# Transformer layer with parallel attention and convolution branches and a gated FFN

A Trainium2 kernel in Tile, and a series of changes to it. Each change is traced through the code, then its result is given.

The kernel streams packed weights through three `raw` slots and splits each unit into a high and a low float32r part, the high part mostly on the scalar engine and the low part on the vector engine. TensorE sums three products of the parts in PSUM banks, first for q, k and v, then for the convolution and gate columns while attention runs beside them. `at` files each side job under a unit, and `slot(u)` issues the unit's products, the "pe" and "act" jobs, the high splits, the "first" jobs, the low splits and the "dve" jobs in that order. Mixing, `w_o`, two layer norms and a convolutional gated FFN follow. `tc.manual_schedule()` is entered for the whole body, and Tile supplies the semaphores and the slots of each tag.

## The inputs

The reference program's inputs, by name, type and shape:

~~~text
x: float32 [1, 256, 1024]
positions: int32 [1, 256]
w_in: float32 [1, 1024, 5120]
b_gate: float32 [1, 2048]
w_attn_out: float32 [1, 512, 1024]
conv_w_mix: float32 [1, 3, 512]
w_conv_out: float32 [1, 512, 1024]
w_o: float32 [1, 1024, 1024]
ln1_g: float32 [1, 1024]
ln1_b: float32 [1, 1024]
w_up: float32 [1, 1024, 5632]
conv_w_ffn: float32 [1, 3, 5632]
w_down: float32 [1, 2816, 1024]
ln2_g: float32 [1, 1024]
ln2_b: float32 [1, 1024]
~~~

## The kernel

This version passes the check below.

~~~python
import math
from contextlib import ExitStack
import concourse.bass as bass
import concourse.tile as tile
from concourse import mybir
from concourse._compat import with_exitstack
F32 = mybir.dt.float32
F32R = mybir.dt.float32r
BF16 = mybir.dt.bfloat16
I32 = mybir.dt.int32
AF = mybir.ActivationFunctionType
ALU = mybir.AluOpType
P = 128
S = 256
D = 1024
KT = D // P
H = 8
HD = 64
AW = 512
CW = 512
DFF = 2816
NP = DFF // P
ALPHA = 2.0 ** 0.25
EPS = 1e-5
SCALE = 1.0 / math.sqrt(HD)
NEG = -1e30
INV_FREQ = [1.0, 0.1939227432012558, 0.03760603070259094, 0.007292664609849453,
            0.0014142135623842478, 0.00027424818836152554, 5.318295734468848e-05,
            1.0313385246263351e-05]
TWO_PI = 6.283185307179586
PI_LO = 3.1415925
MAGIC = 12582912.0
def two_pi_parts(n, bits):
    parts, rest = [], TWO_PI
    for _ in range(n):
        e = math.floor(math.log2(rest))
        q = 2.0 ** (e - bits + 1)
        c = math.floor(rest / q) * q
        parts.append(c)
        rest -= c
    parts.append(rest)
    return parts
CHUNK = 2048
PIECES = {0: (0, 256, 768, 1280, 1792), 1: (0, 768, 1792)}
OFF_B, OFF_C, OFF_H, OFF_G = 3 * AW, 3 * AW + CW, 3 * AW + 2 * CW, 3 * AW + 3 * CW
TAIL = 8
def plan():
    chunks, units, first = [], [], {}
    def chunk(*us):
        c, off = len(chunks), 0
        chunks.append([])
        for k, n, blocks in us:
            chunks[c].append(len(units))
            units.append((c, off, k, n, blocks))
            off += k * n
        assert off <= CHUNK
    def mark(name):
        first[name] = len(units)
    def cols(w, c0):
        chunk(*[(8, P, [(w, 0, 8, c0 + u * P, c0 + (u + 1) * P)]) for u in range(2)])
    def rows(w, k):
        chunk(*[(1, D, [(w, k + u, k + u + 1, 0, D)]) for u in range(2)])
    mark("qkv")
    for k in range(KT):
        chunk((1, S, [("xT", k, k + 1, 0, S)]),
              (2, 512, [("w_in", k, k + 1, 0, 1024)]),
              (1, 512, [("w_in", k, k + 1, 1024, 1536)]))
    for pr in range(2):
        for off in (OFF_H, OFF_C, OFF_B):
            mark((off, pr))
            cols("w_in", off + pr * 256)
    for pr in range(8):
        mark(("g", pr))
        cols("w_in", OFF_G + pr * 256)
    for half in range(2):
        for nm in ("ao", "co"):
            mark((nm, half))
            chunk(*[(4, 256, [(nm, 0, 4, half * 512 + u * 256, half * 512 + u * 256 + 256)]) for u in range(2)])
    mark("wo")
    for k in range(0, 8, 2):
        rows("w_o", k)
    mark("up0")
    for half in range(2):
        chunk(*[(2, 512, [("w_up", k, k + 1, c, c + 256) for k in (4 * half + 2 * u, 4 * half + 2 * u + 1)
                          for c in (0, DFF)]) for u in range(2)])
    for c in range(1, NP // 2):
        mark(("ug", c))
        cols("w_up", c * 256)
        mark(("uv", c))
        cols("w_up", DFF + c * 256)
        d = c - 1
        if 0 <= 2 * d < NP - TAIL:
            mark(("dn", d))
            rows("w_dn", 2 * d)
    for d in range((NP - TAIL) // 2, NP // 2):
        if ("dn", d) not in first:
            mark(("dn", d))
            rows("w_dn", 2 * d)
    return chunks, units, first
def transfers(chunks, units):
    out, at = [], 0
    for c, us in enumerate(chunks):
        end = units[us[-1]][1] + units[us[-1]][2] * units[us[-1]][3]
        cuts = PIECES.get(c, (0, end))
        assert cuts[-1] == end
        out.append([])
        for a, b in zip(cuts, cuts[1:]):
            out[c].append((a, b, at))
            at += P * (b - a)
    return out
@with_exitstack
def layer_kernel(ctx: ExitStack, tc: tile.TileContext, x, wpack, cpack, ln1_g, ln1_b, ln2_g, ln2_b, out):
    nc = tc.nc
    cst = ctx.enter_context(tc.tile_pool(name="cst", bufs=1))
    big = ctx.enter_context(tc.tile_pool(name="big", bufs=1))
    wp = ctx.enter_context(tc.tile_pool(name="wp", bufs=1))
    tmp = ctx.enter_context(tc.tile_pool(name="tmp", bufs=1))
    psum = ctx.enter_context(tc.tile_pool(name="psum", bufs=4, space=bass.MemoryType.PSUM))
    single = ExitStack()
    ps_pool = single.enter_context(tc.tile_pool(name="ps", bufs=4, space=bass.MemoryType.PSUM))
    ctx.enter_context(tc.manual_schedule())
    def acc_bank(name):
        return psum.tile([P, 512], F32, tag="acc", name=name)
    def ps_bank(name):
        return ps_pool.tile([P, 512], F32, tag="ps", name=name)
    def scratch(shape, name, bufs=None, tag="scr"):
        return tmp.tile(shape, F32, tag=tag, name=name, bufs=bufs or 6)
    xr = big.tile([P, 2, D], F32, tag="x", name="xr")
    RAW_BUFS, HL_BUFS = 3, 9
    chunks, plan_units, U = plan()
    blocks = transfers(chunks, plan_units)
    units = [dict(chunk=c, off=off, shape=(k, n), h=None, l=None) for c, off, k, n, _ in plan_units]
    raws = []
    XR_CHUNK = 20
    def issue_dma(c):
        while len(raws) <= c and len(raws) < len(chunks):
            i = len(raws)
            t = wp.tile([P, CHUNK], F32, tag="raw", name=f"raw{i}", bufs=RAW_BUFS)
            raws.append(t)
            for a, b, off in blocks[i]:
                nc.sync.dma_start(t[:, a:b], wpack[off:off + P * (b - a)].rearrange("(p n) -> p n", p=P))
            if i == XR_CHUNK:
                nc.sync.dma_start(xr, x[0].rearrange("(t p) d -> p t d", p=P))
    def alloc(u, part, tag):
        k, n = units[u]["shape"]
        units[u][part] = wp.tile([P, k, n], F32R, tag=tag, name=f"{tag}{u}", bufs=HL_BUFS)
    def split_start(u):
        issue_dma(units[u]["chunk"] + RAW_BUFS - 1)
        alloc(u, "h", "wh")
        alloc(u, "l", "wl")
    def split_h(u):
        issue_dma(units[u]["chunk"] + RAW_BUFS - 1)
        alloc(u, "h", "wh")
        nc.scalar.activation(units[u]["h"], raw_of(u), AF.Copy)
    def split_l(u):
        alloc(u, "l", "wl")
        nc.vector.tensor_tensor(units[u]["l"], raw_of(u), units[u]["h"].bitcast(F32), op=ALU.subtract)
    def raw_of(u):
        un = units[u]
        k, n = un["shape"]
        return raws[un["chunk"]][:, un["off"]:un["off"] + k * n].rearrange("p (k n) -> p k n", k=k)
    def split_part(u, k0, k1, eng=None):
        un = units[u]
        hl_split(un["h"][:, k0:k1], un["l"][:, k0:k1], raw_of(u)[:, k0:k1], eng)
    def split(u, eng=None):
        if u < len(units) and units[u]["h"] is None:
            split_start(u)
            split_part(u, 0, units[u]["shape"][0], eng)
        elif u < len(units) and units[u]["l"] is None:
            split_l(u)
    def low(l, src, h):
        nc.vector.tensor_tensor(l, src, h.bitcast(F32), op=ALU.subtract)
    def hl_split(h, l, src, eng=None):
        nc.scalar.activation(h, src, AF.Copy)
        (eng or nc.vector).tensor_tensor(l, src, h.bitcast(F32), op=ALU.subtract)
    zeros = cst.tile([P, P], BF16, name="zeros")
    nc.vector.memset(zeros, 0.0)
    ident = cst.tile([P, P], F32, name="ident")
    nc.gpsimd.memset(ident, 0.0)
    nc.gpsimd.affine_select(out=ident, in_=ident, compare_op=ALU.not_equal, fill=1.0, base=0,
                            pattern=[[-1, P]], channel_multiplier=1)
    issue_dma(1)
    warm = ps_bank("warm")
    def warm_up(n):
        for i in range(n):
            nc.tensor.matmul(warm[:, 0:P], zeros, zeros, start=True, stop=True)
    warm_up(30)
    mask = cst.tile([P, 384], F32, name="mask")
    nc.gpsimd.memset(mask, 0.0)
    nc.gpsimd.affine_select(out=mask[:, 256:384], in_=mask[:, 256:384], compare_op=ALU.is_ge, fill=NEG, base=0,
                            pattern=[[-1, P]], channel_multiplier=1)
    nc.gpsimd.affine_select(out=mask[:, 0:128], in_=mask[:, 0:128], compare_op=ALU.is_ge, fill=NEG, base=0,
                            pattern=[[-1, P]], channel_multiplier=1)
    MASK = [mask[:, 0:128], mask[:, 128:384]]
    PCOL = [slice(0, 128), slice(128, 384)]
    neghalf = cst.tile([P, 1], F32, name="neghalf")
    nc.gpsimd.memset(neghalf, -0.5)
    neghalf2 = cst.tile([P, 1], F32, name="neghalf2")
    invf = cst.tile([P, 8], F32, name="invf")
    for i, f in enumerate(INV_FREQ):
        nc.gpsimd.memset(invf[:, i:i + 1], f)
    consts = cst.tile([P, 162], F32, name="consts")
    nc.sync.dma_start(consts, cpack)
    posi = consts[:, 160:162].bitcast(I32)
    xT = big.tile([P, KT, 2, S], F32R, tag="xT", name="xT")
    xh, xl = xT[:, :, 0], xT[:, :, 1]
    def w_ffn(tap, j):
        return consts[:, tap * 44 + j:tap * 44 + j + 1]
    def bias_gate(j):
        return consts[:, 132 + j:133 + j]
    def w_mix(tap, j):
        return consts[:, 148 + tap * 4 + j:149 + tap * 4 + j]
    cs = cst.tile([P, 2, 2, 8], F32, name="cs")
    RT = {}
    def rope_tables(part):
        if part == 2:
            nc.scalar.activation(cs, RT["r"], AF.Sin)
            return
        parts = two_pi_parts(6, 4)
        if part == 1:
            n, r = RT["n"], RT["r"]
            for c in parts[1:]:
                nc.vector.scalar_tensor_tensor(r, n, -c, r, op0=ALU.mult, op1=ALU.add)
            nc.vector.tensor_scalar(r[:, 0], r[:, 0], math.pi / 2, None, op0=ALU.add)
            nc.vector.tensor_scalar(r, r, PI_LO, -PI_LO, op0=ALU.min, op1=ALU.max)
            return
        posf = cst.tile([P, 2], F32, name="posf")
        nc.vector.tensor_copy(posf, posi)
        ang = cst.tile([P, 2, 8], F32, name="ang")
        nc.vector.tensor_tensor(ang, posf[:, :, None].to_broadcast([P, 2, 8]),
                                invf[:, None, :].to_broadcast([P, 2, 8]), op=ALU.mult)
        n = RT["n"] = cst.tile([P, 2, 2, 8], F32, name="nrev")
        r = RT["r"] = cst.tile([P, 2, 2, 8], F32, name="rrem")
        for f, ph in ((0, 0.25), (1, 0.0)):
            nc.vector.tensor_scalar(n[:, f], ang, 1.0 / TWO_PI, ph, op0=ALU.mult, op1=ALU.add)
        nc.vector.tensor_scalar(n, n, MAGIC, MAGIC, op0=ALU.add, op1=ALU.subtract)
        for f in range(2):
            nc.vector.scalar_tensor_tensor(r[:, f], n[:, f], -parts[0], ang, op0=ALU.mult, op1=ALU.add)
    def mm3(o, ah, al, bh, bl, start, stop):
        nc.tensor.matmul(o, ah, bh, start=start, stop=False)
        nc.tensor.matmul(o, ah, bl, start=False, stop=False)
        nc.tensor.matmul(o, al, bh, start=False, stop=stop)
    def unit_rows(u, k0, banks, ah, al, first, last, ts=(0, 1)):
        un = units[u]
        nk = un["shape"][0]
        for t in ts:
            for k in range(nk):
                mm3(banks[t], ah[:, k0 + k, t * P:(t + 1) * P], al[:, k0 + k, t * P:(t + 1) * P],
                    un["h"][:, k, :], un["l"][:, k, :], first and k == 0, last and k == nk - 1)
    def cols_wide(u, bank, b, n0=0):
        un = units[u]
        for k in range(un["h"].shape[1]):
            nc.tensor.matmul(bank, un["h"][:, k, n0:n0 + P], b[:, k].rearrange("p a s -> p (a s)"), start=k == 0, stop=False)
    def cols_narrow(u, bank, b, n0=0):
        un = units[u]
        nk = un["l"].shape[1]
        for k in range(nk):
            nc.tensor.matmul(bank[:, 0:S], un["l"][:, k, n0:n0 + P], b[:, k, 0], start=False, stop=k == nk - 1)
    def cols_pair(u, second, banks, b):
        cols_wide(u, banks[-1], b)
        if second:
            cols_narrow(u - 1, banks[0], b)
            cols_narrow(u, banks[1], b)
    LA = 4
    qk = big.tile([P, 2, 2, AW], F32, tag="rows", name="qk")
    qkT = big.tile([P, 2, KT, S], F32R, tag="b16", name="qkT")
    vpt = big.tile([P, 3584], F32R, tag="c16", name="vpt")
    vp = vpt[:, 0:2048].rearrange("p (t g n) -> p t g n", t=2, g=4)
    PT = vpt[:, 2048:3584].rearrange("p (a j n) -> p a j n", a=2, j=2)
    aT = big.tile([P, 4, 2, S], F32R, tag="d8", name="aT")
    yT = big.tile([P, 4, 2, S], F32R, tag="e8", name="yT")
    def rope(t):
        xv = qk[:, t].rearrange("p a (h d) -> p (a h) d", d=HD)[:, :, 0:16].rearrange("p h (i f) -> p h i f", i=2)
        a = scratch([P, 16, 2, 8], f"ra{t}")
        b = scratch([P, 16, 2, 8], f"rb{t}")
        co = cs[:, 0, t][:, None, None, :].to_broadcast([P, 16, 2, 8])
        si = cs[:, 1, t][:, None, None, :].to_broadcast([P, 16, 2, 8])
        nc.vector.tensor_tensor(a, xv, co, op=ALU.mult)
        nc.vector.tensor_tensor(b, xv, si, op=ALU.mult)
        nc.vector.tensor_tensor(xv[:, :, 0, :], a[:, :, 0, :], b[:, :, 1, :], op=ALU.subtract)
        nc.vector.tensor_tensor(xv[:, :, 1, :], a[:, :, 1, :], b[:, :, 0, :], op=ALU.add)
    def qk_transpose(g2):
        b = ps_bank(f"qkt{g2}")
        for gi in range(2):
            g = 2 * g2 + gi
            for t in range(2):
                nc.tensor.transpose(b[:, gi * 256 + t * P:gi * 256 + (t + 1) * P],
                                    qk[:, t, g // 4, (g % 4) * P:(g % 4 + 1) * P], ident)
        QB[g2] = b.rearrange("p (g t) -> p g t", g=2)
    QB = {}
    def qk_h(g2):
        nc.scalar.activation(qkT[:, 0, 2 * g2:2 * g2 + 2, :], QB[g2], AF.Copy)
    def qk_l(g2):
        low(qkT[:, 1, 2 * g2:2 * g2 + 2, :], QB[g2], qkT[:, 0, 2 * g2:2 * g2 + 2, :])
    SB, SM, PR = {}, {}, {}
    def scores(ps):
        for p in ps:
            SB[p] = [ps_bank(f"s{p}_{j}") for j in range(2)]
        for t in range(2):
            n = (t + 1) * P
            for p in ps:
                for a, b in ((0, 0), (0, 1), (1, 0)):
                    for j in range(2):
                        hs = slice(j * HD, (j + 1) * HD)
                        nc.tensor.matmul(SB[p][j][:, t * 256:t * 256 + n], qkT[hs, a, p, t * P:(t + 1) * P],
                                         qkT[hs, b, 4 + p, 0:n], start=a + b == 0, stop=a == 1)
    def masked(p):
        st = tmp.tile([P, 16], F32, tag="st", name=f"st{p}", bufs=4)
        if p == 2:
            SM["late"] = big.tile([P, 2, 2, 384], F32, tag="rows", name="sm23")
        sm = scratch([P, 2, 384], f"sm{p}", tag="pr", bufs=2) if p < 2 else SM["late"][:, p - 2]
        for t in range(2):
            for j in range(2):
                nc.vector.tensor_tensor_reduce(
                    out=sm[:, j, PCOL[t]], in0=SB[p][j][:, t * 256:t * 256 + P * (t + 1)], in1=MASK[t], scale=SCALE,
                    scalar=-3.0e38, op0=ALU.add, op1=ALU.max, accum_out=st[:, 2 * t + j:2 * t + j + 1])
        nc.vector.tensor_scalar(st[:, 4:8], st[:, 0:4], -1.0, None, op0=ALU.mult)
        SM[p] = (sm, st)
    def exps(p):
        sm, st = SM[p]
        for t in range(2):
            for j in range(2):
                i = 2 * t + j
                nc.scalar.activation(sm[:, j, PCOL[t]], sm[:, j, PCOL[t]], AF.Exp, bias=st[:, 4 + i:5 + i],
                                     accum_out=st[:, 8 + i:9 + i])
        PR[p] = (sm, st)
    def normalize(p):
        pr, st = PR[p]
        nc.vector.reciprocal(st[:, 12:16], st[:, 8:12])
        for t in range(2):
            for j in range(2):
                i = 2 * t + j
                nc.vector.tensor_scalar(pr[:, j, PCOL[t]], pr[:, j, PCOL[t]], st[:, 12 + i:13 + i], None, op0=ALU.mult)
    def probs_T(p):
        pr = PR[p][0]
        for j in range(2):
            b = ps_bank(f"ptp{p}_{j}")
            nc.tensor.transpose(b[:, 0:128], pr[:, j, 256:384], ident)
            nc.tensor.transpose(b[:, 128:256], pr[:, j, 0:128], ident)
            nc.tensor.transpose(b[:, 256:384], pr[:, j, 128:256], ident)
            PR[p, j] = b
    def probs_h(p, j):
        nc.scalar.activation(PT[:, 0, j], PR[p, j][:, 0:384], AF.Copy)
    def probs_l(p, j):
        low(PT[:, 1, j], PR[p, j][:, 0:384], PT[:, 0, j])
    def attend(p):
        PR[p, "o"] = [ps_bank(f"av{p}_{j}") for j in range(2)]
        for j in range(2):
            b = PR[p, "o"][j]
            js = slice(j * P, (j + 1) * P)
            nc.tensor.matmul(b, vp[:, 0, p, js], PT[:, :, j, 128:384], start=True, stop=False)
            nc.tensor.matmul(b.rearrange("p (a q) -> p a q", a=2)[:, :, 128:256], vp[:, 1, p, js], PT[:, :, j, 0:128],
                             start=False, stop=True)
    def attend_out(p):
        c = PR[p, "c"] = scratch([P, 2, S], f"ac{p}")
        for j in range(2):
            b, hs, ls = PR[p, "o"][j], slice(j * HD, (j + 1) * HD), slice((1 - j) * HD, (2 - j) * HD)
            nc.scalar.activation(c[hs, 0], b[hs, S:2 * S], AF.Copy)
            nc.scalar.activation(c[hs, 1], b[ls, 0:S], AF.Copy)
        nc.gpsimd.tensor_tensor(c[:, 0], c[:, 0], c[:, 1], op=ALU.add)
    def attend_sum(p):
        c = PR[p, "c"]
        for j in range(2):
            hs = slice(j * HD, (j + 1) * HD)
            nc.vector.tensor_tensor(c[hs, 0], PR[p, "o"][j][hs, 0:S], c[hs, 0], op=ALU.add)
    def attend_hl(p):
        hl_split(aT[:, p, 0, :], aT[:, p, 1, :], PR[p, "c"][:, 0])
    beside = {}
    def at(u, part, f, *a):
        beside.setdefault(u, {}).setdefault(part, []).append((f, a))
    done = {"h": 0, "l": 0}
    SPLIT_LAST = U["up0"]
    def slot(u, products=None):
        if products:
            products()
        mine = beside.pop(u, {})
        for f, a in mine.get("pe", []) + mine.get("act", []):
            f(*a)
        while done["h"] <= min(u + LA + 1, SPLIT_LAST):
            if units[done["h"]]["h"] is None:
                split_h(done["h"])
            done["h"] += 1
        for f, a in mine.get("first", []):
            f(*a)
        while done["l"] <= min(u + LA, SPLIT_LAST):
            if units[done["l"]]["l"] is None:
                split_l(done["l"])
            done["l"] += 1
        for f, a in mine.get("dve", []):
            f(*a)
    def evac_rows(i, banks):
        for t in range(2):
            nc.scalar.activation(qk[:, t, i, :], banks[t], AF.Copy)
    def evac_v(banks):
        for t in range(2):
            b = banks[t].rearrange("p (g j d) -> p g j d", g=4, j=2)
            o = vp[:, t].rearrange("p g (a d) -> p g a d", d=HD)
            hl_split(o[:, :, 0:4:3], o[:, :, 1:3], b)
    C0 = U[(OFF_H, 0)]
    for t in range(2):
        at(C0 + t, "dve", rope, t)
    for g2 in (0, 2, 1, 3):
        at(C0 + 2, "pe", qk_transpose, g2)
        at(C0 + 3, "act", qk_h, g2)
        at(C0 + 3, "dve", qk_l, g2)
    at(C0 + 4, "pe", scores, (0, 1))
    at(C0 + 9, "pe", scores, (2, 3))
    for p, (m, e, n, tr, av) in enumerate(((5, 6, 8, 11, 14), (7, 8, 14, 15, 18), (10, 11, 17, 18, 21), (12, 13, 20, 22, 25))):
        at(C0 + m, "dve", masked, p)
        at(C0 + e, "act", exps, p)
        at(C0 + n, "dve", normalize, p)
        at(C0 + tr, "pe", probs_T, p)
        for j in range(2):
            at(C0 + tr + 1 + j, "act", probs_h, p, j)
            at(C0 + tr + 1 + j, "dve", probs_l, p, j)
        at(C0 + av, "pe", attend, p)
        at(C0 + av + 1, "act", attend_out, p)
        at(C0 + av + 2, "dve", attend_sum, p)
        at(C0 + av + 2, "dve", attend_hl, p)
    def x_split(k):
        issue_dma(k + RAW_BUFS - 1)
        hl_split(xh[:, k, :], xl[:, k, :], raws[k][:, 0:S])
    def qkv_split(k):
        if k < KT:
            x_split(k)
            u = U["qkv"] + 3 * k + 1
            if k < 3:
                split_start(u)
                split_part(u, 0, 1)
                split_part(u, 1, 2)
            split(u)
            split(u + 1)
    def qkv_weights(k, m):
        ua, ub = (units[U["qkv"] + 3 * k + 1 + e] for e in range(2))
        return (ub["h"][:, 0, :], ub["l"][:, 0, :]) if m == 2 else (ua["h"][:, m, :], ua["l"][:, m, :])
    banks = [[acc_bank(f"{m}{t}") for t in range(2)] for m in "qk"] + [[ps_bank(f"v{t}") for t in range(2)]]
    def qkv_passes(k, m, ts, ps):
        wh, wl = qkv_weights(k, m)
        for t in ts:
            for p in ps:
                nc.tensor.matmul(banks[m][t], (xl if p == 2 else xh)[:, k, t * P:(t + 1) * P], wl if p == 1 else wh,
                                 start=k == 0 and p == 0, stop=k == KT - 1 and p == 2)
    split_start(1)
    issue_dma(RAW_BUFS - 1)
    nc.vector.tensor_copy(xh[:, 0, :], raws[0][:, 0:S])
    nc.vector.tensor_tensor(xl[:, 0, :], raws[0][:, 0:S], xh[:, 0, :].bitcast(F32), op=ALU.subtract)
    w0, wh0, wl0 = raw_of(1), units[1]["h"], units[1]["l"]
    nc.vector.tensor_copy(wh0[:, 0], w0[:, 0])
    qkv_passes(0, 0, (0, 1), (0, 2))
    nc.vector.tensor_tensor(wl0[:, 0], w0[:, 0], wh0[:, 0].bitcast(F32), op=ALU.subtract)
    qkv_passes(0, 0, (0, 1), (1,))
    split_part(1, 1, 2)
    qkv_passes(0, 1, (0, 1), (0, 2, 1))
    split(2)
    qkv_passes(0, 2, (0, 1), (0, 2, 1))
    qkv_split(1)
    qkv_split(2)
    for k in range(1, KT):
        for m in range(3):
            if k >= KT - 2 and m < 2:
                split(C0 + 2 * (k - KT + 2) + m)
            qkv_passes(k, m, (0, 1), (0, 1, 2))
            if k == KT - 1:
                if m < 2:
                    evac_rows(m, banks[m])
                else:
                    evac_v(banks[m])
        qkv_split(k + 2)
        if 2 <= k <= 4:
            rope_tables(k - 2)
    done["h"] = done["l"] = C0 + 4
    CB = {}
    def conv_sum_act(nm, pr, e):
        if e == 0:
            CB["s", nm, pr] = scratch([P, 2, S], f"c{nm}{pr}")
        nc.scalar.activation(CB["s", nm, pr][:, e], CB[nm, pr][e][:, S:2 * S], AF.Copy)
    def conv_sum_dve(nm, pr, e):
        s = CB["s", nm, pr][:, e]
        nc.vector.tensor_tensor(s, CB[nm, pr][e][:, 0:S], s, op=ALU.add)
    def conv1(pr):
        z = scratch([P, 2, S + 2], f"z{pr}", tag="z", bufs=1)
        nc.vector.memset(z[:, :, 0:2], 0.0)
        nc.vector.tensor_tensor(z[:, :, 2:S + 2], CB["s", "c", pr], CB["s", "h", pr], op=ALU.mult)
        CB["z", pr] = z
    def conv2_act(pr):
        t = CB["t", pr] = scratch([P, 2, S], f"ct{pr}")
        for e in range(2):
            nc.scalar.activation(t[:, e], CB["z", pr][:, e, 2:S + 2], AF.Copy, scale=w_mix(2, 2 * pr + e))
    def conv2_dve(pr):
        z, t = CB["z", pr], CB["t", pr]
        for e in range(2):
            for tap in (1, 0):
                nc.vector.scalar_tensor_tensor(t[:, e], z[:, e, tap:S + tap], w_mix(tap, 2 * pr + e), t[:, e],
                                               op0=ALU.mult, op1=ALU.add)
    def conv3(pr):
        t = CB["t", pr]
        nc.vector.tensor_tensor(t, CB["s", "b", pr], t, op=ALU.mult)
    def conv4_act(pr):
        nc.scalar.activation(yT[:, 2 * pr:2 * pr + 2, 0, :], CB["t", pr], AF.Copy)
    def conv4_dve(pr):
        low(yT[:, 2 * pr:2 * pr + 2, 1, :], CB["t", pr], yT[:, 2 * pr:2 * pr + 2, 0, :])
    for pr, (c1, c2, c3, c4) in enumerate(((6, 9, 11, 13), (14, 16, 18, 20))):
        at(C0 + c1, "dve", conv1, pr)
        at(C0 + c2, "act", conv2_act, pr)
        at(C0 + c2, "dve", conv2_dve, pr)
        at(C0 + c3, "dve", conv3, pr)
        at(C0 + c4, "act", conv4_act, pr)
        at(C0 + c4, "dve", conv4_dve, pr)
        for nm, off in (("h", OFF_H), ("c", OFF_C), ("b", OFF_B)):
            for e in range(2):
                at(U[(off, pr)] + e + 2, "act", conv_sum_act, nm, pr, e)
                at(U[(off, pr)] + e + 2, "dve", conv_sum_dve, nm, pr, e)
    GB = {}
    gates = None
    def gate_sum_act(j):
        g = GB["s", j] = scratch([P, S], f"gs{j}", tag="gs", bufs=3)
        nc.scalar.activation(g, GB[j][:, S:2 * S], AF.Copy)
    def gate_sum_dve(j):
        g = GB["s", j]
        nc.vector.tensor_tensor(g, GB.pop(j)[:, 0:S], g, op=ALU.add)
    def gate(j):
        nc.scalar.activation(gates[:, j % 8, j // 8, :], GB.pop(("s", j)), AF.Sigmoid, bias=bias_gate(j))
    for j in range(16):
        u = U[("g", 0)] + j
        at(max(u + 3, C0 + 17), "act", gate, j)
        at(u + 2, "act", gate_sum_act, j)
        at(u + 2, "dve", gate_sum_dve, j)
    def two_units(u, names):
        banks = []
        for e in range(2):
            banks.append(acc_bank(names[e]))
            slot(u + e, lambda: cols_pair(u + e, e == 1, banks, xT))
        return banks
    for pr in range(2):
        for nm, off in (("h", OFF_H), ("c", OFF_C), ("b", OFF_B)):
            CB[nm, pr] = two_units(U[(off, pr)], [f"{nm}{pr}{e}" for e in range(2)])
    for j in range(0, 16, 2):
        if j == 2:
            gates = big.tile([P, 8, 2, S], F32, tag="b16", name="gates")
        GB[j], GB[j + 1] = two_units(U[("g", 0)] + j, [f"g{j + e}" for e in range(2)])
    mT = big.tile([P, 2, KT, S], F32R, tag="c16", name="mT")
    single.close()
    pairs = ctx.enter_context(tc.tile_pool(name="pairs", bufs=2, space=bass.MemoryType.PSUM))
    def ps_pair(name):
        return pairs.tile([P, 2, 512], F32, tag="pair", name=name)
    M = {}
    def mix_act(i):
        t = M["t", i] = scratch([P, 2, S], f"m{i}")
        nc.scalar.activation(t, M[i][:, :, S:2 * S], AF.Copy)
    def mix_sum(i):
        t = M["t", i]
        nc.vector.tensor_tensor(t, M.pop(i)[:, :, 0:S], t, op=ALU.add)
    def mix_dve(i):
        t = M["t", i]
        nc.vector.tensor_tensor(t, gates[:, i], t, op=ALU.mult)
        nc.gpsimd.tensor_tensor(t[:, 0], t[:, 0], t[:, 1], op=ALU.add)
    def mix_h(i):
        nc.scalar.activation(mT[:, 0, i, :], M["t", i][:, 0], AF.Copy)
    def mix_l(i):
        low(mT[:, 1, i, :], M.pop(("t", i))[:, 0], mT[:, 0, i, :])
    Y0 = U[("ao", 0)]
    def mixed(i):
        M[i] = ps_pair(f"y{i}")
        half, e, n0 = i // 4, i // 2 % 2, i % 2 * P
        parts = [(U[("co", half)] + e, M[i][:, 1], yT, n0), (U[("ao", half)] + e, M[i][:, 0], aT, n0)]
        if i == 0:
            for part in parts:
                cols_wide(*part)
                cols_narrow(*part)
        else:
            for f in (cols_wide, cols_narrow):
                for part in parts:
                    f(*part)
    for i in range(8):
        at(Y0 + i + 1, "act", mix_act, i)
        at(Y0 + i + 1, "first" if i else "dve", mix_sum, i)
        at(Y0 + i + 1, "dve", mix_dve, i)
    for i in range(8):
        at(Y0 + i + 2, "act", mix_h, i)
        at(Y0 + i + 2, "dve", mix_l, i)
    for i in range(8):
        slot(Y0 + i, lambda: mixed(i))
    ln1 = big.tile([P, 2, D], F32, tag="d8", name="ln1")
    for i, g in enumerate((ln1_g, ln1_b)):
        nc.gpsimd.dma_start(ln1[:, i, :], bass.AP(tensor=g.tensor, offset=g.offset, ap=[[0, P], [1, D]]))
    def norm_stats(r, stats, pieces):
        mv = tmp.tile([P, 4], F32, tag="mv", name="mv", bufs=4)
        nc.vector.bn_aggr(mv[:, 0:2], stats[:, 0:pieces, :])
        nc.gpsimd.tensor_tensor(mv[:, 3:4], mv[:, 1:2], neghalf, op=ALU.pow)
        return mv
    def norm_apply(o, r, mv, g, b):
        nc.vector.scalar_tensor_tensor(o, r, mv[:, 0:1], g, op0=ALU.subtract, op1=ALU.mult)
        nc.vector.scalar_tensor_tensor(o, o, mv[:, 3:4], b, op0=ALU.mult, op1=ALU.add)
    def norm_second(r, mv, ln, cs):
        nc.vector.scalar_tensor_tensor(r[:, cs], r[:, cs], mv[:, 3:4], ln[:, 1, cs], op0=ALU.mult, op1=ALU.add)
    def norm_first(r, mv, ln, cs):
        nc.vector.scalar_tensor_tensor(r[:, cs], r[:, cs], mv[:, 0:1], ln[:, 0, cs], op0=ALU.subtract, op1=ALU.mult)
    x1 = big.tile([P, 2, D], F32, tag="rows", name="x1")
    x1T = big.tile([P, KT, 2, S], F32R, tag="xT", name="x1T")
    def with_eps(stats):
        nc.vector.tensor_scalar(stats[:, 0, 2:3], stats[:, 0, 2:3], EPS * D, None, op0=ALU.add)
    def residual(t, nh, bank, res, r, stats, piece, c0, c1):
        nc.vector.scalar_tensor_tensor(r[:, c0:c1], res[:, t, c0:c1], ALPHA, bank[:, c0 - nh * 512:c1 - nh * 512],
                                       op0=ALU.mult, op1=ALU.add)
        nc.vector.bn_stats(stats[:, piece, :], r[:, c0:c1])
        if piece == 0:
            with_eps(stats)
    def norm1(t, r, stats):
        mv = norm_stats(r, stats, 2)
        for c in range(2):
            cc = slice(c * 512, (c + 1) * 512)
            norm_apply(x1[:, t, cc], r[:, cc], mv, ln1[:, 0, cc], ln1[:, 1, cc])
    def wo_rows(k, t, banks, nhs=(0, 1)):
        un = units[U["wo"] + k]
        for nh in nhs:
            mm3(banks[nh], mT[:, 0, k, t * P:(t + 1) * P], mT[:, 1, k, t * P:(t + 1) * P],
                un["h"][:, 0, nh * 512:(nh + 1) * 512], un["l"][:, 0, nh * 512:(nh + 1) * 512], k == 0, k == 7)
    r1 = [xr[:, t] for t in range(2)]
    st1 = [tmp.tile([P, 4, 6], F32, tag="stats", name=f"stats{t}", bufs=2) for t in range(2)]
    banks = [acc_bank(f"o0{nh}") for nh in range(2)]
    for k in range(8):
        slot(U["wo"] + k, lambda: wo_rows(k, 0, banks))
    for nh in range(2):
        residual(0, nh, banks[nh], xr, r1[0], st1[0], nh, nh * 512, nh * 512 + 512)
    norm1(0, r1[0], st1[0])
    nc.scalar.activation(neghalf2, neghalf, AF.Silu)
    banks = [acc_bank(f"o1{nh}") for nh in range(2)]
    for k in range(4):
        wo_rows(k, 1, banks)
        if k < 3:
            split(U["up0"] + 1 + k)
    for k in range(4, 8):
        wo_rows(k, 1, banks, (0,))
    def x1_transpose(t, cs=(0, 1)):
        for c in cs:
            b = acc_bank(f"x1t{t}{c}")
            for j in range(4):
                nc.tensor.transpose(b[:, j * P:(j + 1) * P], x1[:, t, (4 * c + j) * P:(4 * c + j + 1) * P], ident)
            hl_split(x1T[:, 4 * c:4 * c + 4, 0, t * P:(t + 1) * P], x1T[:, 4 * c:4 * c + 4, 1, t * P:(t + 1) * P],
                     b.rearrange("p (j t) -> p j t", j=4))
    ln2 = big.tile([P, 2, D], F32, tag="e8", name="ln2")
    for i, g in enumerate((ln2_g, ln2_b)):
        nc.gpsimd.dma_start(ln2[:, i, :], bass.AP(tensor=g.tensor, offset=g.offset, ap=[[0, P], [1, D]]))
    FT = {}
    PB = {}
    def f_tile(i):
        g = i // 8
        if g not in FT:
            FT[g] = big.tile([P, 8, 2, S], F32R, tag=("b16", "c16", "b16")[g], name=f"f{g}")
        return FT[g][:, i % 8]
    def ffn0_act(i):
        PB["b", i] = scratch([P, 2, S], f"fb{i}")
        nc.scalar.activation(PB["b", i], PB[i][:, :, S:2 * S], AF.Copy)
    def ffn0_dve(i):
        both = PB.pop(("b", i))
        nc.vector.tensor_tensor(both, PB[i][:, :, 0:S], both, op=ALU.add)
        PB[i] = both.rearrange("p a t -> p (a t)")
    def ffn1_act(i):
        PB["c", i] = [scratch([P, S], f"fc{i}_{a}", tag="fc", bufs=4) for a in range(2)]
        for a, j in ((0, i), (1, NP + i)):
            nc.scalar.activation(PB["c", i][a], PB[i][:, a * S:(a + 1) * S], AF.Copy, scale=w_ffn(2, j))
    def ffn1_dve(i):
        pb = PB[i]
        for a, j in ((0, i), (1, NP + i)):
            c = PB["c", i][a]
            nc.vector.scalar_tensor_tensor(c[:, 1:S], pb[:, a * S:a * S + S - 1], w_ffn(1, j), c[:, 1:S],
                                           op0=ALU.mult, op1=ALU.add)
            nc.vector.scalar_tensor_tensor(c[:, 2:S], pb[:, a * S:a * S + S - 2], w_ffn(0, j), c[:, 2:S],
                                           op0=ALU.mult, op1=ALU.add)
    def ffn2_act(i):
        PB["s", i] = scratch([P, S], f"fs{i}")
        nc.scalar.activation(PB["s", i], PB["c", i][0], AF.Silu)
    def ffn2_dve(i):
        PB["f", i] = scratch([P, S], f"ff{i}")
        nc.vector.tensor_tensor(PB["f", i], PB.pop(("s", i)), PB.pop(("c", i))[1], op=ALU.mult)
    def ffn3_act(i):
        nc.scalar.activation(f_tile(i)[:, 0, :], PB["f", i], AF.Copy)
    def ffn3_dve(i):
        ft = f_tile(i)
        nc.vector.tensor_tensor(ft[:, 1, :], PB.pop(("f", i)), ft[:, 0, :].bitcast(F32), op=ALU.subtract)
    FFN = ((ffn0_act, ffn0_dve), (ffn1_act, ffn1_dve), (ffn2_act, ffn2_dve), (ffn3_act, ffn3_dve))
    residual(1, 0, banks[0], xr, r1[1], st1[1], 0, 0, 512)
    x1_transpose(0)
    for k in range(4, 8):
        wo_rows(k, 1, banks, (1,))
    residual(1, 1, banks[1], xr, r1[1], st1[1], 1, 512, 1024)
    norm1(1, r1[1], st1[1])
    u0 = U["up0"]
    rows = {}
    def up0_rows(t):
        bank = acc_bank("up0_1") if t else ps_pair("up0_0")[:, 0]
        for c in range(4):
            if t == 0 and c == 3:
                x1_transpose(1, (0,))
            unit_rows(u0 + c, 2 * c, {t: bank}, x1T[:, :, 0], x1T[:, :, 1], c == 0, c == 3, ts=(t,))
        rr = scratch([P, 512], f"up0r_{t}")
        rows[t] = rr
        return bank, rr
    b0, r0 = up0_rows(0)
    x1_transpose(1, (1,))
    nc.scalar.activation(r0, b0, AF.Copy)
    for v in range(4, 8):
        split(u0 + v)
    b1, r1 = up0_rows(1)
    nc.scalar.activation(r1, b1, AF.Copy)
    for i in range(2):
        PB[i] = acc_bank(f"pb{i}")
    def up0_T(i):
        for a in range(2):
            for t in range(2):
                nc.tensor.transpose(PB[i][:, a * S + t * P:a * S + (t + 1) * P],
                                    rows[t][:, a * 256 + i * P:a * 256 + (i + 1) * P], ident)
    dacc = [[acc_bank(f"d{t}{nh}") for nh in range(2)] for t in range(2)]
    def down(i, ts=(0, 1), nhs=(0, 1)):
        un = units[U[("dn", i // 2)] + i % 2]
        ft = f_tile(i)
        for t in ts:
            for nh in nhs:
                mm3(dacc[t][nh], ft[:, 0, t * P:(t + 1) * P], ft[:, 1, t * P:(t + 1) * P],
                    un["h"][:, 0, nh * 512:(nh + 1) * 512], un["l"][:, 0, nh * 512:(nh + 1) * 512],
                    i == 0, i == NP - 1 or (t == 1 and nh == 1 and i == NP - TAIL - 1))
    def down_part(i, bank, c):
        un = units[U[("dn", i // 2)] + i % 2]
        ft = f_tile(i)
        mm3(bank[:, 0:256], ft[:, 0, P:2 * P], ft[:, 1, P:2 * P],
            un["h"][:, 0, c * 256:(c + 1) * 256], un["l"][:, 0, c * 256:(c + 1) * 256], i == NP - TAIL, i == NP - 1)
    pending = []
    def take(n):
        out = []
        for stage, i in list(pending):
            if len(out) < n and i not in [p for _, p in out]:
                out.append((stage, i))
                pending.remove((stage, i))
        return out
    seq = []
    for c in range(1, NP // 2):
        for e in range(2):
            i = 2 * c + e
            seq.append(("g", i, U[("ug", c)] + e))
            seq.append(("v", i, U[("uv", c)] + e))
            d = i - 3
            if 0 <= d < NP - TAIL:
                seq.append(("d", d, U[("dn", d // 2)] + d % 2))
    for d in range(NP - TAIL, NP):
        seq.append(("t", d, U[("dn", d // 2)] + d % 2))
    done = {"h": u0 + 8 - seq[0][2], "l": u0 + 8 - seq[0][2]}
    def slot(k, stages):
        for st, i in stages:
            FFN[st][0](i)
        la = LA if k < 20 else LA + 1
        while done["h"] < min(len(seq), k + la + 2):
            split_h(seq[done["h"]][2])
            done["h"] += 1
        while done["l"] < min(len(seq), k + la + 1):
            split_l(seq[done["l"]][2])
            done["l"] += 1
        for st, i in stages:
            FFN[st][1](i)
    tail_from = next(k for k, s in enumerate(seq) if s[0] == "t")
    for k, (kind, i, u) in enumerate(seq[:tail_from]):
        if kind == "g":
            pair, first_unit = ps_pair(f"pb{i}"), u
            cols_wide(u, pair[:, 0], x1T)
        elif kind == "v":
            cols_wide(u, pair[:, 1], x1T)
            cols_narrow(first_unit, pair[:, 0], x1T)
            cols_narrow(u, pair[:, 1], x1T)
            PB[i] = pair
        else:
            down(i)
        if k == 0:
            up0_T(0)
            up0_T(1)
            pending.extend([(st, p) for p in range(2) for st in (1, 2, 3)])
        stages = take(2 if k > 11 or len(pending) > 6 else 1)
        if kind == "v":
            stages.insert(0, (0, i))
            pending.extend([(st, i) for st in (1, 2, 3)])
        slot(k, stages)
    def finish(t):
        r = x1[:, t]
        stats = tmp.tile([P, 4, 6], F32, tag="stats", name=f"rstats{t}", bufs=2)
        if t == 0:
            for k in range(TAIL):
                down(NP - TAIL + k, (t,))
                slot(tail_from + k, take(2))
            assert not pending
            for nh in range(2):
                residual(t, nh, dacc[t][nh], x1, r, stats, nh, nh * 512, nh * 512 + 512)
        else:
            for i in range(NP - TAIL, NP):
                down(i, (t,), (0,))
            nc.vector.scalar_tensor_tensor(r[:, 512:1024], x1[:, t, 512:1024], ALPHA, dacc[t][1], op0=ALU.mult, op1=ALU.add)
            for c in range(2):
                residual(t, 0, dacc[t][0], x1, r, stats, c, c * 256, c * 256 + 256)
            for c in range(2, 4):
                bank = ps_pair(f"e{c}")[:, 0]
                for i in range(NP - TAIL, NP):
                    down_part(i, bank, c)
                nc.vector.tensor_tensor(r[:, c * 256:c * 256 + 256], r[:, c * 256:c * 256 + 256], bank[:, 0:256], op=ALU.add)
                nc.vector.bn_stats(stats[:, c, :], r[:, c * 256:c * 256 + 256])
        mv = norm_stats(r, stats, 2 if t == 0 else 4)
        if t == 0:
            for c in range(2):
                cc = slice(c * 512, (c + 1) * 512)
                norm_apply(r[:, cc], r[:, cc], mv, ln2[:, 0, cc], ln2[:, 1, cc])
                nc.sync.dma_start(out[0, t * P:(t + 1) * P, cc], r[:, cc])
            return
        for c in range(2):
            norm_first(r, mv, ln2, slice(c * 512, c * 512 + 512))
        for cc, queue in ((slice(0, 640), nc.sync), (slice(640, D), nc.scalar)):
            norm_second(r, mv, ln2, cc)
            queue.dma_start(out[0, t * P:(t + 1) * P, cc], r[:, cc])
    for t in range(2):
        finish(t)
_INS = ['x', 'ln1_g', 'ln1_b', 'ln2_g', 'ln2_b']
def packed(inputs):
    import numpy as np
    f = {k: np.asarray(v) for k, v in inputs.items()}
    mats = dict(xT=f["x"][0].T, w_in=f["w_in"][0], ao=f["w_attn_out"][0], co=f["w_conv_out"][0], w_o=f["w_o"][0],
                w_up=f["w_up"][0], w_dn=f["w_down"][0])
    chunks, units, _ = plan()
    rows = np.zeros((len(chunks), P, CHUNK), np.float32)
    for c, off, k, n, blocks in units:
        for w, k0, k1, c0, c1 in blocks:
            m = (k1 - k0) * (c1 - c0)
            rows[c, :, off:off + m] = mats[w][k0 * P:k1 * P, c0:c1].reshape(k1 - k0, P, c1 - c0).transpose(1, 0, 2).reshape(P, m)
            off += m
    wpack = np.concatenate([rows[c, :, a:b].ravel() for c, cuts in enumerate(transfers(chunks, units)) for a, b, _ in cuts])
    cpack = np.concatenate([f["conv_w_ffn"][0].reshape(3, 2 * NP, P).transpose(2, 0, 1).reshape(P, 6 * NP),
                            f["b_gate"][0].reshape(16, P).T,
                            f["conv_w_mix"][0].reshape(3, 4, P).transpose(2, 0, 1).reshape(P, 12),
                            f["positions"][0].astype(np.int32).reshape(2, P).T.copy().view(np.float32)], axis=1)
    return dict(wpack=wpack, cpack=np.ascontiguousarray(cpack))
def kernel(**inputs):
    import numpy as np
    import concourse.bacc as bacc
    from concourse.bass_utils import run_bass_kernel_spmd
    nc = bacc.Bacc("TRN2", target_bir_lowering=False, num_devices=1)
    arrays, aps = {}, {}
    for name, a in {**{n: np.ascontiguousarray(inputs[n]) for n in _INS}, **packed(inputs)}.items():
        arrays[f"in_{name}"] = a
        aps[name] = nc.dram_tensor(f"in_{name}", a.shape, mybir.dt.from_np(a.dtype), kind="ExternalInput").ap()
    o = nc.dram_tensor("out_0", (1, S, D), F32, kind="ExternalOutput").ap()
    with tile.TileContext(nc) as tc:
        layer_kernel(tc, *(aps[n] for n in ("x", "wpack", "cpack", "ln1_g", "ln1_b", "ln2_g", "ln2_b")), o)
    r = run_bass_kernel_spmd(nc, [arrays], core_ids=[0])
    return r.results[0]["out_0"]
~~~

## The check

Each version is built for the chip and then run in the instruction-level simulator with its race detector on. The run must end, and the outputs must be finite and agree with the reference within bounds. A version can fail by a data race (a PSUM bank conflict among them), a semaphore race, a deadlock, NaN or inf, wrong values, a read of memory that it has not written, or a refusal by the build. The simulator fills memory that was never written with NaN and refuses most reads of bytes that still belong to an earlier tile. Tile gives a tile its slot at its first write; tiles of one tag take their slots in the order in which the code first writes them, while other ready work may be reordered; a deadlock over slots is found when the kernel is built.

## Change 1, to the kernel above

~~~diff
--- before.py
+++ after.py
@@ -553,7 +553,7 @@
     def mix_dve(i):
         t = M["t", i]
         nc.vector.tensor_tensor(t, gates[:, i], t, op=ALU.mult)
-        nc.gpsimd.tensor_tensor(t[:, 0], t[:, 0], t[:, 1], op=ALU.add)
+        nc.vector.tensor_tensor(t[:, 0], t[:, 0], t[:, 1], op=ALU.add)
     def mix_h(i):
         nc.scalar.activation(mT[:, 0, i, :], M["t", i][:, 0], AF.Copy)
     def mix_l(i):
~~~

The change moves the in-place add of the two halves of `t` in `mix_dve` from `nc.gpsimd` to `nc.vector`. Two things are to be checked: whether `mix_h` and `mix_l` read `t[:, 0]` only after the vector add has written it, and whether the longer vector queue still lets the `pair` banks and `scr` slots be released for later `mixed` and `mix_act` calls.

`mix_dve(i)` is filed under "dve" of slot `Y0 + i + 1`. It now queues two vector instructions: the product into `t`, then the add into `t[:, 0]`, whose output coincides exactly with its first input. `mix_h(i)` and `mix_l(i)` belong to slot `Y0 + i + 2`, so both readers are written after the add. Tile tracks `t[:, 0]` and makes the scalar copy, the vector subtraction and the add itself wait for their producers. `slot` runs "act" before "dve", so `mix_l(i)` pops `("t", i)` only after `mix_h(i)` has used it.

The bank pair `M[i]` is read by `mix_act(i)` and `mix_sum(i)` in slot `Y0 + i + 1`, before `mixed(i + 2)`, which reuses one of the two `pair` slots. The adds ahead of `mix_sum(i)` come from earlier `mix_dve` calls and need only their own products, never a later `mixed`.

Scratch `m{i}` lives from `mix_act(i)` to `mix_l(i)`. When `mix_act(i)` writes, only `m{i-1}` still has readers to come, so at most two of six `scr` slots are in use. No queue waits on an entry behind it.

Verdict: it passes the check.

Result: the version passed the check.

## Change 2, to the kernel above

~~~diff
--- before.py
+++ after.py
@@ -499,7 +499,7 @@
         nc.scalar.activation(yT[:, 2 * pr:2 * pr + 2, 0, :], CB["t", pr], AF.Copy)
     def conv4_dve(pr):
         low(yT[:, 2 * pr:2 * pr + 2, 1, :], CB["t", pr], yT[:, 2 * pr:2 * pr + 2, 0, :])
-    for pr, (c1, c2, c3, c4) in enumerate(((6, 9, 11, 13), (14, 16, 18, 20))):
+    for pr, (c1, c2, c3, c4) in enumerate(((6, 10, 11, 13), (13, 16, 18, 21))):
         at(C0 + c1, "dve", conv1, pr)
         at(C0 + c2, "act", conv2_act, pr)
         at(C0 + c2, "dve", conv2_dve, pr)
~~~

The change moves `conv2_act` and `conv2_dve` of pair 0 and `conv4_act` and `conv4_dve` of pair 1 one unit later, and `conv1` of pair 1 one unit earlier. Two things are to be checked: whether the single `z` slot is free of pair 0's reads when `z1` is first written, and whether each `scr` tile finds a slot whose earlier holder's last reader precedes it.

Units here are counted from `C0`. Tag `z` has `bufs=1`. `conv1(0)` writes `z0` at unit 6, and its readers `conv2_act(0)` and `conv2_dve(0)` now stand at unit 10. `conv1(1)` first writes `z1` at unit 13, so the memset waits only on readers queued three units earlier. Its inputs are ready: the "h" sums of pair 1 fall at 8 and 9, the "c" sums at 10 and 11. `conv3(0)` at 11 still follows `conv2` at 10, and `conv2` of pair 1 at 16 follows `z1`.

The `scr` tag has six slots. At 10, `ct0` and then `cc1` join `cb0` and `ch1`, which makes four. `conv3(0)` ends `cb0` at 11, so `cb1` at 12 makes four again. At 13 `conv1(1)` ends `ch1` and `cc1`, and `conv4_dve(0)` ends `ct0`. `ac0` at 15 and `ct1` at 16 join `cb1`, giving three.

`conv3(1)` ends `cb1` at 18 and `attend_hl(0)` ends `ac0` at 16, so `ac1` at 19 makes two. `ct1` ends at 21, before `ac2` at 22. `yT` is complete at 21, and `mixed(0)` reads it at 28.

Verdict: it passes the check.

Result: the version passed the check.

## Change 3, to the kernel above

~~~diff
--- before.py
+++ after.py
@@ -405,7 +405,7 @@
         at(C0 + 3, "dve", qk_l, g2)
     at(C0 + 4, "pe", scores, (0, 1))
     at(C0 + 9, "pe", scores, (2, 3))
-    for p, (m, e, n, tr, av) in enumerate(((5, 6, 8, 11, 14), (7, 8, 14, 15, 18), (10, 11, 17, 18, 21), (12, 13, 20, 22, 25))):
+    for p, (m, e, n, tr, av) in enumerate(((5, 6, 8, 11, 14), (7, 8, 14, 15, 18), (10, 11, 17, 19, 22), (12, 13, 19, 21, 24))):
         at(C0 + m, "dve", masked, p)
         at(C0 + e, "act", exps, p)
         at(C0 + n, "dve", normalize, p)
~~~

The change delays the transposes and `attend` of head pair 2 by one unit and advances `normalize`, the transposes and `attend` of pair 3 by one unit. Two things are to be checked: whether `attend(2)` reads `PT` before `probs_h` and `probs_l` of pair 3 overwrite it, and whether the four `ps` banks are released in time for the new order of `probs_T` and `attend`.

Units are counted from `C0`. `probs_h(2, j)` and `probs_l(2, j)` fill `PT` at units 20 and 21, and `attend(2)` reads it at 22. `probs_h(3, 0)` and `probs_l(3, 0)` also stand at 22, but `slot` takes the "pe" list before the "act" list and the "dve" list last. The read is therefore written first, and Tile makes both overwrites wait for it. Pair 3 fills `PT` at 22 and 23, and `attend(3)` reads at 24. `normalize` runs at 17 and 19, ahead of the transposes at 19 and 21.

The `ps` tag has four banks. At 19 the two `av1` banks are held, and `probs_T(2)` takes the other two. At 20 `attend_sum(1)` ends both `av1` banks and `probs_l(2, 0)` ends one more, so `probs_T(3)` at 21 finds three free and takes two.

`probs_l(2, 1)` ends the last pair 2 transpose at 21, so `attend(2)` at 22 finds two. The pair 3 transposes end at 22 and 23, so `attend(3)` at 24 finds two while `av2` waits for `attend_sum(2)`, later in that same unit.

Verdict: it passes the check.

Result: the version passed the check.

## Change 4, on top of change 3

~~~diff
--- before.py
+++ after.py
@@ -184,7 +184,7 @@
     def warm_up(n):
         for i in range(n):
             nc.tensor.matmul(warm[:, 0:P], zeros, zeros, start=True, stop=True)
-    warm_up(30)
+    warm_up(36)
     mask = cst.tile([P, 384], F32, name="mask")
     nc.gpsimd.memset(mask, 0.0)
     nc.gpsimd.affine_select(out=mask[:, 256:384], in_=mask[:, 256:384], compare_op=ALU.is_ge, fill=NEG, base=0,
@@ -363,11 +363,15 @@
         for j in range(2):
             hs = slice(j * HD, (j + 1) * HD)
             nc.vector.tensor_tensor(c[hs, 0], PR[p, "o"][j][hs, 0:S], c[hs, 0], op=ALU.add)
-    def attend_hl(p):
-        hl_split(aT[:, p, 0, :], aT[:, p, 1, :], PR[p, "c"][:, 0])
+    def attend_h(p):
+        nc.scalar.activation(aT[:, p, 0, :], PR[p, "c"][:, 0], AF.Copy)
+    def attend_l(p):
+        low(aT[:, p, 1, :], PR[p, "c"][:, 0], aT[:, p, 0, :])
     beside = {}
     def at(u, part, f, *a):
         beside.setdefault(u, {}).setdefault(part, []).append((f, a))
+    def at_once(u, part, f, *a):
+        beside.setdefault(u, {}).setdefault(part, []).insert(0, (f, a))
     done = {"h": 0, "l": 0}
     SPLIT_LAST = U["up0"]
     def slot(u, products=None):
@@ -416,7 +420,8 @@
         at(C0 + av, "pe", attend, p)
         at(C0 + av + 1, "act", attend_out, p)
         at(C0 + av + 2, "dve", attend_sum, p)
-        at(C0 + av + 2, "dve", attend_hl, p)
+        at(C0 + av + (4 if p == 0 else 3), "act", attend_h, p)
+        at(C0 + av + (4 if p < 2 else 3), "dve", attend_l, p)
     def x_split(k):
         issue_dma(k + RAW_BUFS - 1)
         hl_split(xh[:, k, :], xl[:, k, :], raws[k][:, 0:S])
@@ -482,16 +487,15 @@
         nc.vector.memset(z[:, :, 0:2], 0.0)
         nc.vector.tensor_tensor(z[:, :, 2:S + 2], CB["s", "c", pr], CB["s", "h", pr], op=ALU.mult)
         CB["z", pr] = z
-    def conv2_act(pr):
-        t = CB["t", pr] = scratch([P, 2, S], f"ct{pr}")
-        for e in range(2):
-            nc.scalar.activation(t[:, e], CB["z", pr][:, e, 2:S + 2], AF.Copy, scale=w_mix(2, 2 * pr + e))
-    def conv2_dve(pr):
+    def conv2_act(pr, e):
+        if e == 0:
+            CB["t", pr] = scratch([P, 2, S], f"ct{pr}")
+        nc.scalar.activation(CB["t", pr][:, e], CB["z", pr][:, e, 2:S + 2], AF.Copy, scale=w_mix(2, 2 * pr + e))
+    def conv2_dve(pr, e):
         z, t = CB["z", pr], CB["t", pr]
-        for e in range(2):
-            for tap in (1, 0):
-                nc.vector.scalar_tensor_tensor(t[:, e], z[:, e, tap:S + tap], w_mix(tap, 2 * pr + e), t[:, e],
-                                               op0=ALU.mult, op1=ALU.add)
+        for tap in (1, 0):
+            nc.vector.scalar_tensor_tensor(t[:, e], z[:, e, tap:S + tap], w_mix(tap, 2 * pr + e), t[:, e],
+                                           op0=ALU.mult, op1=ALU.add)
     def conv3(pr):
         t = CB["t", pr]
         nc.vector.tensor_tensor(t, CB["s", "b", pr], t, op=ALU.mult)
@@ -499,10 +503,11 @@
         nc.scalar.activation(yT[:, 2 * pr:2 * pr + 2, 0, :], CB["t", pr], AF.Copy)
     def conv4_dve(pr):
         low(yT[:, 2 * pr:2 * pr + 2, 1, :], CB["t", pr], yT[:, 2 * pr:2 * pr + 2, 0, :])
-    for pr, (c1, c2, c3, c4) in enumerate(((6, 9, 11, 13), (14, 16, 18, 20))):
+    for pr, (c1, c2, c3, c4) in enumerate(((6, (9, 9), 11, 13), (15, (18, 21), 22, 24))):
         at(C0 + c1, "dve", conv1, pr)
-        at(C0 + c2, "act", conv2_act, pr)
-        at(C0 + c2, "dve", conv2_dve, pr)
+        for e in range(2):
+            at(C0 + c2[e], "act", conv2_act, pr, e)
+            at(C0 + c2[e], "dve", conv2_dve, pr, e)
         at(C0 + c3, "dve", conv3, pr)
         at(C0 + c4, "act", conv4_act, pr)
         at(C0 + c4, "dve", conv4_dve, pr)
@@ -523,8 +528,8 @@
     for j in range(16):
         u = U[("g", 0)] + j
         at(max(u + 3, C0 + 17), "act", gate, j)
-        at(u + 2, "act", gate_sum_act, j)
-        at(u + 2, "dve", gate_sum_dve, j)
+        at_once(u + 2, "act", gate_sum_act, j)
+        at_once(u + 2, "dve", gate_sum_dve, j)
     def two_units(u, names):
         banks = []
         for e in range(2):
~~~

The change lengthens the warm-up, separates `attend_hl` into `attend_h` and `attend_l`, issues `conv2` per half at new units, and puts the gate sums first in their lists through `at_once`. Two things are to be checked: whether `attend_sum` has finished each `PR[p, "c"]` before `attend_h` reads it, and whether each `gate_sum_act` finds a `gs` slot released by a `gate` issued before it.

`attend_sum(p)` is filed at `av + 2` with `av` equal to 14, 18, 22 and 24, so at units 16, 20, 24 and 26 counted from `C0`. `attend_h(p)` stands at 18, 21, 25 and 27, and `attend_l(p)` at 18, 22, 25 and 27. Each sum is written before its readers and Tile orders them over `c[:, 0]`, so this place holds.

Tag `gs` has `bufs=3`. With `u` equal to `C0 + 12 + j`, `gate_sum_act(0)`, `(1)` and `(2)` fill the three slots at 14, 15 and 16. Their last readers are `gate(0)`, `gate(1)` and `gate(2)`, which `max(u + 3, C0 + 17)` files all at 17. `gate_sum_act(3)` falls at 17 too. The three gates are already in that "act" list when `at_once` runs `insert(0, (f, a))`, which puts the sum in front of them.

The Trainium skill's page on PSUM calls ScalarE's queue strict FIFO. The write of `gs3` waits for a slot that only a gate behind it on the same queue can release. `split_h` of unit 22, which lies in chunk 19, is behind it too, so `raw19` stays held and the weight loads stop.

Verdict: it deadlocks.

Result: the version deadlocked.

~~~text
DeadlockException: Deadlock detected!
Tile gs3_1093 (needed by I-1094, InstActivation from kernel.py::522) is waiting for a slot of tag 'gs' of pool 'tmp' (bufs=3); all of that tag's slots are held by gs0_984, gs1_1029, gs2_1057.
Tile raw22_1183 (needed by I-1184, InstDMACopy from kernel.py::141) is waiting for a slot of tag 'raw' of pool 'wp' (bufs=3); all of that tag's slots are held by raw19_959, raw20_1037, raw21_1099.
If the tiles on a line above must be live at the same time, raise bufs= for their tag or give some of them another tag.
  line 850, in kernel: with tile.TileContext(nc) as tc:
~~~

## Change 5, to the kernel above

~~~diff
--- before.py
+++ after.py
@@ -573,7 +573,7 @@
                     f(*part)
     for i in range(8):
         at(Y0 + i + 1, "act", mix_act, i)
-        at(Y0 + i + 1, "first" if i else "dve", mix_sum, i)
+        at(Y0 + i + 1, "first", mix_sum, i)
         at(Y0 + i + 1, "dve", mix_dve, i)
     for i in range(8):
         at(Y0 + i + 2, "act", mix_h, i)
~~~

The change registers `mix_sum(0)` under "first" like the other `mix_sum` calls, so it is issued before that slot's `split_l` calls rather than after them. Two things are to be checked: whether every `wl` tile that `mixed(0)` reads is written ahead of `mix_sum(0)` on the vector queue, and whether `mix_act(0)` fills `M["t", 0]` before `mix_sum(0)` reads it and `mix_dve(0)` follows.

`mixed(0)` reads units `U[("co", 0)]`, which is `Y0 + 2`, and `U[("ao", 0)]`, which is `Y0`. `slot(u)` issues `split_l` through `u + LA`, so slot `Y0 - 1` has already queued the low parts through `Y0 + 3`. The `split_l` that now falls behind `mix_sum(0)` in slot `Y0 + 1` is that of unit `Y0 + 5`, the second "ao" unit of half 1, which `mixed(6)` is the first to read. TensorE can thus finish `mixed(0)` without it.

`slot` runs the "act" list before the "first" list, so `mix_act(0)` has created and queued the write of `M["t", 0]` when `mix_sum(0)` is traced, and Tile makes the sum wait for that copy. Ahead of `mix_act(0)` on the scalar queue in this slot stand `gate(14)` and `gate_sum_act(15)`. `gate(14)` needs `gate_sum_dve(14)` of slot `Y0`, already ahead on the vector queue.

`gate_sum_dve(15)` now follows `mix_sum(0)`, but its reader `gate(15)` is in slot `Y0 + 2`, behind `mix_act(0)`. `mix_dve(0)` stays in the "dve" list, after the sum. No wait points backwards.

Verdict: it passes the check.

Result: the version passed the check.
